# A change to a kernel

A Trainium2 kernel in Tile. Each change is traced through the code before it is run; then its result is given, and at the end why.

## The inputs

From the reference program:

~~~python
D_MODEL = 1024
BATCH = 1
SEQ = 256
DEPTH = 2
CTX_LEN = 256
GRID_W = 64
N_HEADS = 8
HEAD_DIM = 64
V_DIM = 2 * HEAD_DIM
QK_W = N_HEADS * 2 * HEAD_DIM
ATTN_WIDTH = N_HEADS * V_DIM
N_FGROUPS = 4
FGROUP_DIM = 128
FOURIER_WIDTH = N_FGROUPS * FGROUP_DIM
F_OFF = 2 * QK_W + ATTN_WIDTH
G_OFF = F_OFF + FOURIER_WIDTH
IN_WIDTH = G_OFF + 2 * D_MODEL
D_FF = 2816
AXIS_DIM = HEAD_DIM // 2
ROPE_BASE = 10000.0
Q_BLOCK = 128
N_MOD = 9
EPS = 1e-6
DEPTH_2 = 1
HEAD_DIM_A = 64
WIDTH_A = D_MODEL // 2
N_HEADS_A = WIDTH_A // HEAD_DIM_A
HEAD_DIM_B = 64
WIDTH_B = D_MODEL // 2
N_HEADS_B = WIDTH_B // HEAD_DIM_B
CONV_K = 5
CHUNK = 64
N_DIR = 2
N_GROUPS = 4
EXPERTS_PER_GROUP = 8
N_EXPERTS = N_GROUPS * EXPERTS_PER_GROUP
TOP_K = 2
D_EXPERT = D_MODEL // 4
N_MOD_2 = 6
NEG_INF = -1e30
SPLIT_WIDTHS = (3 * WIDTH_A, WIDTH_A, 2 * N_DIR * N_HEADS_A,
                2 * WIDTH_B, WIDTH_B, WIDTH_B, 2 * N_DIR * N_HEADS_B, 2 * D_MODEL)
D_IN = sum(SPLIT_WIDTHS)
def setup_inputs(seed=0):
    out = dict(first_inputs(seed))
    for name, value in second_inputs(seed + 1).items():
        if name != "x":
            out[name + "_2"] = value
    return out
def setup_inputs(seed=0):
    import zlib
    import numpy as np
    out = dict(_drawn_inputs(seed))
    spreads = {}
    factors = {'b_mod': 3.855,
     'b_gate': 8.0,
     'lam_params': 3.078,
     'subln_g': 2.938,
     'ada_b_2': 4.746,
     'norm_mix_g_2': 8.0,
     'norm_ffn_g_2': 8.0,
     'gdn_norm_g_2': 8.0,
     'mlstm_i_bias_2': 64.0,
     'mlstm_f_bias_2': 3.054,
     'mlstm_norm_g_2': 64.0,
     'final_norm_g_2': 8.107}
    for name, (base, spread) in spreads.items():
        noise = np.random.default_rng([zlib.crc32(name.encode()), seed]).standard_normal(out[name].shape)
        drawn = base * np.exp(spread * noise) if base else spread * noise
        out[name] = __import__('jax').numpy.asarray(drawn.astype(out[name].dtype))
    for name, factor in factors.items():
        out[name] = (out[name] * factor).astype(out[name].dtype)
    return out
~~~

## The kernel

This version passes the check below. Parts that the changes do not touch are left out, as marked.

~~~python
import math
from contextlib import ExitStack
import numpy as np
import concourse.bass as bass
import concourse.tile as tile
from concourse import mybir
F32 = mybir.dt.float32
F32R = mybir.dt.float32r
AF = mybir.ActivationFunctionType
OP = mybir.AluOpType
AX = mybir.AxisListType
PSUM = bass.MemoryType.PSUM
BF16 = mybir.dt.bfloat16
I32 = mybir.dt.int32
NE, CAP = 32, 64
BIG = -3.0e38
D = 1024
NK = D // 128
T = 512
S = 256
DFF = 2816
EPS = 1e-6
CTX, LAT = 0, 1
BOTH = slice(0, T)
LATS = slice(S, T)
def f32(ap):
    return ap.bitcast(F32)
class Kernel:
    def __init__(self, ctx, tc, A, NW=4, NTMP=6):
        self.tc, self.nc, self.A = tc, tc.nc, A
        e = ctx.enter_context
        self.cp = e(tc.tile_pool(name="const", bufs=1))
        self.wp = e(tc.tile_pool(name="w", bufs=NW))
        self.tp = e(tc.tile_pool(name="tmp", bufs=NTMP))
        self.pp = e(tc.tile_pool(name="ps", bufs=8, space=PSUM))
        nc = self.nc
        self.ident = self.cp.tile([128, 128], F32, name="ident")
# ... lines 38 to 40 left out
        self.ones = self.cp.tile([128, 128], F32, name="ones")
        nc.vector.memset(self.ones, 1.0)
        self.eps = self.cp.tile([128, 2], F32, name="eps")
        nc.vector.memset(self.eps[:, 0:1], EPS)
        nc.vector.memset(self.eps[:, 1:2], 4 * EPS)
        self.sel8 = self.cp.tile([128, 8], F32, name="sel8")
# ... lines 47 to 50 left out
    def block(self, n, nch):
        st = ExitStack()
        self.act = st.enter_context(self.tc.tile_pool(name=f"act{n}", bufs=nch))
        self.bp = st.enter_context(self.tc.tile_pool(name=f"blk{n}", bufs=1))
        return st
    def ch(self, dt=F32, name="ch"):
        return self.act.tile([128, T], dt, tag="ch", name=name)
    def tmp(self, dt=F32, name="t"):
        return self.tp.tile([128, T], dt, tag="t", name=name)
    def hf(self, dt=F32, name="h", w=S):
        return self.tp.tile([128, S + 4], dt, tag="h", name=name, bufs=12)[:, :w]
    def ps(self, name="ps"):
        return self.pp.tile([128, T], F32, tag="ps", name=name, bufs=4)
    def pa(self, name="pa"):
        return self.pp.tile([128, T], F32, tag="pa", name=name, bufs=4)
    def columns(self, parts, name):
# ... lines 67 to 74 left out
        pt = self.ps("pcol")
        nc.tensor.matmul(pt[:, :n], rows[:n, :128], self.ident[:n, :n], start=True, stop=True)
        out = self.cp.tile([128, n], F32, name=name)
        nc.vector.tensor_copy(out, pt[:, :n])
        return out
    def wraw(self, name="wraw"):
        return self.wp.tile([128, NK, 256], F32, tag="raw", name=name, bufs=3)
    def weights(self, src, k0, nk, c0, ncol=256, nsplit=2):
        nc = self.nc
        raw = self.wraw()[:, :nk, :ncol]
        hi = self.wp.tile([128, NK, 256], F32R, tag="w", name="whi")[:, :nk, :ncol]
        lo = self.wp.tile([128, NK, 256], F32R, tag="w", name="wlo")[:, :nk, :ncol]
        nc.sync.dma_start(raw, src[k0 * 128:(k0 + nk) * 128, c0:c0 + ncol].rearrange("(k p) c -> p k c", p=128))
        st = (nk + nsplit - 1) // nsplit
        for a in range(0, nk, st):
            b = min(nk, a + st)
            nc.scalar.copy(hi[:, a:b], raw[:, a:b])
            nc.vector.tensor_tensor(lo[:, a:b], raw[:, a:b], f32(hi[:, a:b]), op=OP.subtract)
        return hi, lo
    def mm3(self, ps, w, u, first, last):
        nc = self.nc
        (wh, wl), (uh, ul) = w, u
        nc.tensor.matmul(ps, wh, uh, start=first, stop=False)
        nc.tensor.matmul(ps, wh, ul, start=False, stop=False)
        nc.tensor.matmul(ps, wl, uh, start=False, stop=last)
    def ada_setup(self, ccols, nstream, name):
        nc = self.nc
        sc = self.cp.tile([128, nstream * NK], F32, name=name + "s")
        nc.scalar.activation(sc, ccols, AF.Silu)
        cm = self.cp.tile([128, NK, 32], F32, name=name)
        nc.vector.memset(cm, 0.0)
        for s in range(nstream):
            nc.vector.tensor_copy(cm[:, :, s], sc[:, s * NK:(s + 1) * NK])
        return cm
    def ada(self, cm, wsrc, i, bias, out):
        nc = self.nc
        acc = self.ps("pada")
        for q in range(4):
            w = self.wraw("wada").rearrange("p (k q) c -> p k (q c)", k=2)
            nc.sync.dma_start(w, wsrc[q * 256:(q + 1) * 256, i * D:(i + 1) * D].rearrange("(k p) c -> p k c", p=128))
            for k in range(2):
                for g in range(4):
                    nc.tensor.matmul(acc[32 * g:32 * g + 32, :256], cm[:, 2 * q + k, :],
                                     w[:, k, g * 256:(g + 1) * 256],
                                     start=(q == 0 and k == 0), stop=(q == 3 and k == 1))
        ev = self.tmp(name="eada")
        nc.scalar.copy(ev[:, :256], acc[:, :256])
        pt = self.ps("pada2")
        for j in range(2):
            nc.tensor.matmul(pt[:, 8 * j:8 * j + 8], ev[:, 128 * j:128 * j + 128], self.sel8, start=True, stop=True)
        for j in range(2):
            nc.vector.tensor_tensor(out[:, j::2, :], pt[:, 8 * j:8 * j + 8].rearrange("p (g s) -> p g s", s=2),
                                    bias[:, j:NK:2].unsqueeze(2).to_broadcast([128, 4, 2]), op=OP.add)
    def rstd(self, x, s, scale=None):
        nc = self.nc
        acc = self.hf(name="sqacc")
        nc.scalar.activation(acc, x[0][s], AF.Square)
        for c in range(1, NK):
            sq = self.hf(name="sq")
            nc.scalar.activation(sq, x[c][s], AF.Square)
            nc.vector.tensor_tensor(acc, acc, sq, op=OP.add)
        pt = self.ps("pst")[:, :S]
        nc.tensor.matmul(pt, self.ones, acc, start=True, stop=True)
        return self.rsqrt(pt, D)
    def rsqrt(self, sums, n, tag="rs", k=1):
# ... lines 140 to 143 left out
        else:
            y = self.tp.tile(sh, F32, tag=tag, name="rs_y", bufs=4)
            t = self.tp.tile(sh, F32, tag=tag, name="rs_t", bufs=4)
# ... lines 147 to 151 left out
    def modulated(self, x, gs, sh, streams):
        nc = self.nc
        r = {s: self.rstd(x, s) for s in streams}
        U = []
        for c in range(NK):
            hi, lo = self.ch(F32R, "uh"), self.ch(F32R, "ul")
            for s in streams:
                sl = slice(s * S, (s + 1) * S)
                t = self.hf(name="ut")
                nc.vector.scalar_tensor_tensor(t, x[c][s], gs[:, c, s:s + 1], r[s], op0=OP.mult, op1=OP.mult)
                nc.scalar.activation(hi[:, sl], t, AF.Identity, bias=sh[:, c, s:s + 1])
                nc.vector.scalar_tensor_tensor(lo[:, sl], t, sh[:, c, s:s + 1], f32(hi[:, sl]),
                                               op0=OP.add, op1=OP.subtract)
            U.append((hi, lo))
        return U
    def scale_cols(self, g, sc, name):
        nc = self.nc
        o = self.cp.tile([128, NK, 2], F32, name=name)
        nc.vector.scalar_tensor_tensor(o, sc, 1.0, g.unsqueeze(2).to_broadcast([128, NK, 2]),
                                       op0=OP.add, op1=OP.mult)
        return o
    def update(self, x, m, ps, gate, streams):
        for s in streams:
            sl = slice(s * S, (s + 1) * S)
            self.nc.vector.scalar_tensor_tensor(x[m][s], ps[:, sl], gate[:, m, s:s + 1], x[m][s],
                                                op0=OP.mult, op1=OP.add)
    def ffn(self, x, U, w_in, w_out, gate, streams):
        nc = self.nc
        sl = BOTH if len(streams) == 2 else LATS
        nchunk = DFF // 128
        for a in range(0, nchunk, 8):
            b = min(a + 8, nchunk)
            H = []
            for j in range(a, b, 2):
                W = [self.weights(w_in, 0, NK, off + j * 128) for off in (0, DFF)]
                P = [self.ps("pab") for _ in range(4)]
                def mms(i, k):
                    wi = W[i // 2]
                    c = (i % 2) * 128
                    self.mm3(P[i][:, sl], [t[:, k, c:c + 128] for t in wi], [t[:, sl] for t in U[k]],
                             k == 0, k == NK - 1)
                if j == 0:
                    for k in range(NK):
                        for i in range(4):
                            mms(i, k)
                else:
                    for i in (0, 2, 1, 3):
                        for k in range(NK):
                            mms(i, k)
                for i in range(2):
                    t = self.tmp(name="silu")
                    nc.scalar.activation(t[:, sl], P[i][:, sl], AF.Silu)
                    nc.vector.tensor_tensor(t[:, sl], t[:, sl], P[2 + i][:, sl], op=OP.mult)
                    hi, lo = self.ch(F32R, "hh"), self.ch(F32R, "hl")
                    nc.scalar.copy(hi[:, sl], t[:, sl])
                    nc.vector.tensor_tensor(lo[:, sl], t[:, sl], f32(hi[:, sl]), op=OP.subtract)
                    H.append((hi, lo))
            for c in range(4):
                w = self.weights(w_out, a, b - a, c * 256)
                for i in range(2):
                    p = self.ps("py")
                    for k in range(b - a):
                        self.mm3(p[:, sl], [t[:, k, i * 128:(i + 1) * 128] for t in w], [t[:, sl] for t in H[k]],
                                 k == 0, k == b - a - 1)
                    self.update(x, 2 * c + i, p, gate, streams)
    def load_x(self, ctx=True):
        nc = self.nc
        x = [(self.bp.tile([128, S], F32, name=f"xc{c}") if ctx else None, self.cp.tile([128, S], F32, name=f"xl{c}")) for c in range(NK)]
        rows = []
        for s, src in ((CTX, self.A["ctx"]), (LAT, self.A["x"])):
            for t in range(2):
                hs = [self.ch(name="xin") for _ in range(2)]
                for h in range(2):
                    nc.sync.dma_start(hs[h], src[0, t * 128:(t + 1) * 128, h * 512:(h + 1) * 512])
                rows.append(hs)
        for c in range(NK):
            p = self.ps("px")
            for t in range(4):
                nc.tensor.transpose(p[:, t * 128:(t + 1) * 128], rows[t][c // 4][:, (c % 4) * 128:(c % 4) * 128 + 128],
                                    self.ident)
            for s in range(0 if ctx else 1, 2):
                nc.scalar.copy(x[c][s], p[:, s * S:(s + 1) * S])
        return x
    def mixer_consts(self):
        nc = self.nc
        self.hcol = self.bp.tile([128, 8, 32], F32, name="hcol")
        nc.vector.memset(self.hcol, 0.0)
        for h in range(8):
            nc.vector.memset(self.hcol[:, h, h:h + 1], 1.0)
    def lam(self, l, lam_init):
        nc = self.nc
        lp = self.tmp(name="lp")
        src = self.A["lam_params"][l]
        nc.sync.dma_start(lp[:, :256], bass.AP(tensor=src.tensor, offset=src.offset, ap=[[0, 128], [1, 256]]))
        s = self.bp.tile([128, 4], F32, name=f"lam{l}")
# ... lines 247 to 251 left out
        nc.vector.tensor_tensor(s[:, 2:3], s[:, 0:1], s[:, 1:2], op=OP.subtract)
        nc.vector.tensor_scalar(s[:, 3:4], s[:, 2:3], float(lam_init), None, op0=OP.add)
        return s[:, 3:4]
    def gemm_t(self, src, U, nk, c0, nchunk, sl, done, first=False):
        for m in range(0, nchunk, 2):
            w = self.weights(src, 0, nk, c0 + m * 128)
            P = [self.ps("pg") for _ in range(2)]
            def mms(i, k):
                self.mm3(P[i][:, sl], [t[:, k, i * 128:(i + 1) * 128] for t in w], U[k], k == 0, k == nk - 1)
            if first and m == 0:
                for k in range(nk):
                    for i in range(2):
                        mms(i, k)
                for i in range(2):
                    done(m + i, P[i])
            else:
                for i in range(2):
                    for k in range(nk):
                        mms(i, k)
                    done(m + i, P[i])
            yield
    def gemm_rows(self, src, U, c0, ncol, toks, done, first=False):
        for c in range(0, ncol, 256):
            w = self.weights(src, 0, NK, c0 + c)
            P = {}
            def mms(t, k):
                u = [x[:, t * 128:(t + 1) * 128] for x in U[k]]
                self.mm3r(P[t], u, [x[:, k, :] for x in w], k == 0, k == NK - 1)
            if first and c == 0:
                for t in toks:
                    P[t] = self.ps("pr")[:, :256]
                for k in range(NK):
                    for t in toks:
                        mms(t, k)
                for t in toks:
                    done(t, c, P[t])
            else:
                for t in toks:
                    P[t] = self.ps("pr")[:, :256]
                    for k in range(NK):
                        mms(t, k)
                    done(t, c, P[t])
    def mm3r(self, ps, u, w, first, last):
        nc = self.nc
        (uh, ul), (wh, wl) = u, w
        nc.tensor.matmul(ps, uh, wh, start=first, stop=False)
        nc.tensor.matmul(ps, uh, wl, start=False, stop=False)
        nc.tensor.matmul(ps, ul, wh, start=False, stop=last)
    def split(self, src, sl, name):
        nc = self.nc
        hi, lo = self.ch(F32R, name + "h"), self.ch(F32R, name + "l")
        nc.scalar.copy(hi[:, sl], src)
        nc.vector.tensor_tensor(lo[:, sl], src, f32(hi[:, sl]), op=OP.subtract)
        return hi, lo
    def attend(self, h, Q, K, V, lam, q0, nkeys, out):
        nc = self.nc
        nkt = nkeys // 128
        P = []
        st = self.tp.tile([128, 8], F32, tag="st", name="st", bufs=8)
# ... lines 311 to 315 left out
        E = []
# ... lines 317 to 335 left out
    def mixer(self, x, U, l, last, lam_init, gcol, bg, gate, fill=lambda: None):
        nc, A = self.nc, self.A
        w = A["w_in"][l]
        qstreams = (LAT,) if last else (CTX, LAT)
        qsl = LATS if last else BOTH
        lam = self.lam(l, lam_init)
        gc = self.cp.tile([128, 1], F32, name=f"subg{l}")
        nc.vector.tensor_scalar(gc, gcol, float(1.0 - lam_init), None, op0=OP.mult)
        hb = self.cp.tile([128, 16], F32, name=f"hb{l}")
        nc.vector.tensor_scalar(hb, bg, 0.5, None, op0=OP.mult)
        hgate = self.cp.tile([128, NK, 2], F32, name=f"hgate{l}")
        nc.vector.tensor_scalar(hgate, gate, 0.5, None, op0=OP.mult)
        rope = self.bp.tile([128, T], F32, tag="rope", name="rope")
        nc.sync.dma_start(rope, A["rope"])
        cos, sin = rope[:, :S], rope[:, S:]
        Q, K = [], []
        cut = lambda X: [(a[:, qsl], b[:, qsl]) for a, b in X]
        UQ = cut(U)
        def qk(dst, streams, sc):
            def done(m, p):
                t = self.ch(name="qk")
                dst.append(t)
                if CTX in streams:
                    nc.scalar.activation(t[:, :S], p[:, :S], AF.Copy, scale=sc)
                r = self.tmp(name="rp")
                nc.scalar.activation(r[:, :S], p[:, LATS], AF.Copy, scale=sc)
                nc.vector.stream_shuffle(r[:, S:], r[:, :S], mask=[i ^ 16 for i in range(32)])
                nc.vector.tensor_tensor(t[:, LATS], r[:, :S], cos, op=OP.mult)
                nc.vector.tensor_tensor(r[:, S:], r[:, S:], sin, op=OP.mult)
                nc.vector.tensor_tensor(t[:, LATS], t[:, LATS], r[:, S:], op=OP.add)
            return done
        def pair(m):
            for _ in self.gemm_t(w, UQ, NK, m * 256, 2, qsl, qk(Q, qstreams, 0.125)):
                pass
            for _ in self.gemm_t(w, U, NK, 1024 + m * 256, 2, BOTH, qk(K, (CTX, LAT), 1.0)):
                pass
        V = [[self.ch(name="v") for _ in range(2)] for _ in range(4)]
        def vdone(t, c, p):
            nc.scalar.copy(V[t][c // 512][:, c % 512:c % 512 + 256], p)
        self.gemm_rows(w, U, 2048, 1024, range(4), vdone, first=True)
        Fr = {}
        def fdone(t, c, p):
            if c == 0:
                Fr[t] = self.ch(name="f")
            nc.scalar.copy(Fr[t][:, c:c + 256], p)
# ... lines 381 to 387 left out
        Y = [(self.ch(F32R, "yh"), self.ch(F32R, "yl")) for _ in range(4)]
# ... lines 389 to 402 left out
        GA, GF = [], []
        def gdone(dst, m0):
            def done(m, p):
                t = self.ch(name="gate")
                nc.scalar.activation(t[:, qsl], p[:, qsl], AF.Tanh, bias=hb[:, m0 + m:m0 + m + 1], scale=0.5)
                dst.append(t)
            return done
        def frdone(m, p):
            nc.vector.scalar_tensor_tensor(GF[m][:, qsl], GF[m][:, qsl], 1.0, p[:, qsl], op0=OP.add, op1=OP.mult)
        for _ in self.gemm_t(w, UQ, NK, 4608, 8, qsl, gdone(GF, 8)):
            pass
        for _ in self.gemm_t(A["w_four_out"][l], cut(Y), 4, 0, 8, qsl, frdone):
            pass
        O, ends = [], []
        pst = self.pa("pst")
        pair(1)
        def head_done(h, o):
            sq = self.tmp(name="sqo")
            nc.scalar.activation(sq[:, qsl], o[:, qsl], AF.Square)
            ends.append(nc.tensor.matmul(pst[:32, qsl], self.hcol[:, h, :], sq[:, qsl], start=(h == 0), stop=(h == 7)))
            if h in (1, 3):
                pair(2 + h // 2)
        prev = None
        for h in range(8):
            o = self.ch(name="o")
            O.append(o)
            for s in qstreams:
                for q0 in (s * S, s * S + 128):
                    u = self.attend(h, Q, K, V, lam, q0, T if s == LAT else S, o[:, q0:q0 + 128])
                    next(u)
                    if prev:
                        next(prev[0], None)
                        if prev[1] is not None:
                            head_done(*prev[1])
                    prev = (u, (h, o) if (s, q0) == (LAT, S + 128) else None)
        next(prev[0], None)
        head_done(*prev[1])
        fill()
        gates = self.gemm_t(w, UQ, NK, 3584, 8, qsl, gdone(GA, 0))
        for h in (3, 3, 5, 7):
            with self.tc.issue_after(ends[h].ins):
                next(gates)
        R = {s: self.rsqrt(pst[:32, s * S:(s + 1) * S], 128) for s in qstreams}
        ON = []
# ... lines 447 to 454 left out
        M = []
        def adone(m, p):
            t = self.tmp(name="mg")
            nc.vector.scalar_tensor_tensor(t[:, qsl], GA[m][:, qsl], 1.0, p[:, qsl], op0=OP.add, op1=OP.mult)
            nc.vector.tensor_tensor(t[:, qsl], t[:, qsl], GF[m][:, qsl], op=OP.add)
            M.append(self.split(t[:, qsl], qsl, "mg"))
        for _ in self.gemm_t(A["w_attn_out"][l], cut(ON), NK, 0, 8, qsl, adone, first=True):
            pass
        def odone(m, p):
            self.update(x, m, p, hgate, qstreams)
        for _ in self.gemm_t(A["w_o"][l], cut(M), NK, 0, 8, qsl, odone, first=True):
            pass
    def pair(self, dt=F32, name="pr"):
        return self.ch(dt, name).rearrange("p (a b) -> p a b", a=2)
    def tpair(self, dt=F32, name="tpr"):
        return self.tmp(dt, name).rearrange("p (a b) -> p a b", a=2)
    def sums(self, X, scale=None):
        nc = self.nc
        acc = self.hf(name="sqacc")
        for c in range(NK):
            sq = acc if c == 0 else self.hf(name="sq")
            nc.scalar.activation(sq, X[c], AF.Square, scale=1.0 if scale is None else scale[:, c:c + 1])
            if c:
                nc.vector.tensor_tensor(acc, acc, sq, op=OP.add)
        pt = self.ps("pst")[:, :S]
        nc.tensor.matmul(pt, self.ones, acc, start=True, stop=True)
        return pt
    def modulate2(self, X, r, gs, sh):
        nc = self.nc
        U = []
# ... lines 485 to 493 left out
        return U
    def final_and_mod(self, X, fg, gs, sh):
        nc = self.nc
        p1 = self.sums(X)
        p2 = self.sums(X, fg)
        r1 = self.rsqrt(p1, D)
        s2 = self.hf(name="s2")
        nc.vector.tensor_tensor(s2, p2, r1, op=OP.mult)
        nc.vector.tensor_tensor(s2, s2, r1, op=OP.mult)
        r2 = self.rsqrt(s2, D)
        for c in range(NK):
            nc.vector.scalar_tensor_tensor(X[c], X[c], fg[:, c:c + 1], r1, op0=OP.mult, op1=OP.mult)
        return self.modulate2(X, r2, gs, sh)
    def block2_consts(self):
        nc, A = self.nc, self.A
        c = self.bp
        self.scanm = c.tile([128, 2, S], F32, name="scanm")
        nc.sync.dma_start(self.scanm, A["scanm"])
        self.lvl = c.tile([128, 7, 2, 128], BF16, name="lvl")
        for l in range(0, 7, 2):
            n = min(2, 7 - l)
            t = self.tmp(name="lvlt").rearrange("p (l d c) -> p l d c", l=2, d=2)
            nc.sync.dma_start(t[:, :n], A["lvl"][:, l:l + n])
            nc.vector.tensor_copy(self.lvl[:, l:l + n], t[:, :n])
        self.blk = c.tile([128, 128], F32, name="blk")
        nc.sync.dma_start(self.blk, A["blk"])
        self.blk2 = c.tile([128, 2], F32, name="blk2")
        nc.sync.dma_start(self.blk2, A["blk2"])
        self.selm = c.tile([64, 2, 64], F32, name="selm")
        nc.sync.dma_start(self.selm, A["selm"])
        gp = c.tile([64, 4], F32, name="gatep")
        nc.vector.memset(gp, 0.0)
        nc.sync.dma_start(gp[:, 1:2], A["gsign"])
        for d in range(2):
            for r, n in ((16 * d, "gdn_dt_bias_2"), (32 + 16 * d, "mlstm_i_bias_2"), (40 + 16 * d, "mlstm_f_bias_2")):
                nc.sync.dma_start(gp[r:r + 8, 0:1], A[n][0, d].unsqueeze(1))
            nc.sync.dma_start(gp[16 * d:16 * d + 8, 2:3], A["gdn_a_log_2"][0, d].unsqueeze(1))
        nc.scalar.activation(gp[:, 2:3], gp[:, 2:3], AF.Exp)
        nc.vector.tensor_scalar(gp[:, 2:3], gp[:, 2:3], -1.0, None, op0=OP.mult)
        self.gatep = gp
    def gate_rows(self, U):
        nc, A = self.nc, self.A
        w_in = A["w_in_2"][0]
        raw = self.wraw()[:, :, :64]
        hi = self.wp.tile([128, NK, 256], F32R, tag="w", name="whi")[:, :, :64]
        lo = self.wp.tile([128, NK, 256], F32R, tag="w", name="wlo")[:, :, :64]
        for i, c0 in enumerate((2048, 4128)):
            nc.sync.dma_start(raw[:, :, 32 * i:32 * i + 32], w_in[:, c0:c0 + 32].rearrange("(k p) c -> p k c", p=128))
        nc.scalar.copy(hi, raw)
        nc.vector.tensor_tensor(lo, raw, f32(hi), op=OP.subtract)
# ... lines 544 to 547 left out
        sp, zz = (self.bp.tile([64, S], F32, name="g_" + n) for n in ("sp", "zz"))
# ... lines 549 to 577 left out
        cols = []
        for n, src in (("beta", y), ("im", ii), ("em", lf)):
# ... lines 580 to 582 left out
            o = self.bp.tile([128, 2, 64], F32, name="c_" + n)
# ... lines 584 to 599 left out
    def decay(self, row, src, d, bias):
# ... lines 601 to 603 left out
        E = self.tmp(name="E")
# ... lines 605 to 613 left out
        for jt, sl in full:
# ... lines 615 to 619 left out
    def products(self, KT, QT, hp, want):
        nc = self.nc
        out = []
        for X in want:
            p = self.ps("pkk")
            for jt in range(2):
                nc.tensor.matmul(p[:, jt * S:(jt + 1) * S], KT[hp, jt * 128:(jt + 1) * 128], X[hp, :], start=True, stop=True)
            out.append(p)
        return out
    def gdn_prep(self, h, kT, qT, sp, beta):
# ... lines 630 to 635 left out
        P = []
        bt = self.ch(name="Bt").rearrange("p (a b) -> p a b", b=128)
        off = self.tp.tile([128, 2, 128], F32, tag="off", name="off", bufs=3)
# ... lines 639 to 653 left out
    def inverses(self, Bs):
        nc = self.nc
        def mk(n):
            return self.bp.tile([128, 4, 128], F32, tag="iv", name=n, bufs=7)
        def mask(l, flip):
            m = self.lvl[:, l] if not flip else self.lvl[:, l, ::-1]
            return m.unsqueeze(2).to_broadcast([128, 2, 2, 128])
        def bank(n):
            return self.pa(n).rearrange("p (a b) -> p a b", b=128)
        four = lambda a: a.rearrange("p (d j) b -> p d j b", d=2)
        n = range(len(Bs))
        XT, X, R = [None for _ in n], [None for _ in n], [None for _ in n]
# ... lines 666 to 694 left out
    def gdn_out(self, h, state, XT, V, sqn, OA):
        nc = self.nc
        P, _, off = state
        hc = slice(64 * h, 64 * h + 64)
        W = self.tp.tile([128, 2, 2, 64], F32, tag="W", name="W", bufs=3)
# ... lines 700 to 707 left out
        r = self.tp.tile([128, 2, 64], F32, tag="Wr", name="Wr", bufs=3)
# ... lines 709 to 722 left out
    def mlstm_head(self, h, kT, qT, V, zz, im, em, OB):
# ... lines 724 to 739 left out
        dn = self.tp.tile([128, 2, 2], F32, tag="dn", name="dn", bufs=4)
        t = self.tp.tile([128, 2, 64], F32, tag="Wr", name="mt", bufs=3)
# ... lines 742 to 750 left out
    def head_norm(self, O, center):
        nc = self.nc
        for it in range(2):
            o = O[:, it]
            st = self.tp.tile([128, 8], F32, tag="hn", name="hn", bufs=6)
# ... lines 756 to 761 left out
            ss = self.tp.tile([128, 8], F32, tag="hn", name="hn", bufs=6)
            nc.vector.tensor_reduce(ss, sq, axis=AX.X, op=OP.add)
            r = self.rsqrt(ss, 64, tag="hn2")
            nc.vector.tensor_tensor(o, o, r.unsqueeze(2).to_broadcast([128, 8, 64]), op=OP.mult)
    def gated_t(self, O, gcols, gate, name, sig):
        nc = self.nc
        out = []
# ... lines 769 to 785 left out
    def mixer2(self, X, U, cw, mw, gA, gB, gate, more=lambda: None):
        nc, A = self.nc, self.A
        w = A["w_in_2"][0]
        sl = slice(0, S)
        sp, zz, (beta, im, em) = self.gate_rows(U)
        half = self.bp.tile([128, 16], F32, name="halves")
# ... lines 792 to 794 left out
        gate, gB, gA = half[:, 0:NK], half[:, 8:12], half[:, 12:13]
        def conv_group(c0, n, wc, name):
            out = []
            def done(m, p):
                if m % 2 == 0:
                    out.append(self.pair(name=name))
                self.conv(p[:, :S], [wc[:, k, m:m + 1] for k in range(5)], out[-1][:, m % 2])
            for _ in self.gemm_t(w, U, NK, c0, n, sl, done, first=(name == "ak")):
                pass
            return [o[:, a] for o in out for a in range(2)]
# ... lines 805 to 821 left out
        sqn = self.bp.tile([128, 2, 8], F32, name="sqn")
# ... lines 823 to 825 left out
        V = [self.ch(name="V") for _ in range(2)]
# ... lines 827 to 833 left out
        Vb = [self.bp.tile([128, 8, 65], F32, name=f"Vb{i}") for i in range(2)]
        for it in range(2):
            nc.gpsimd.memset(Vb[it][:, :, 64:65], 1.0)
        def bvdone(t, c, p):
            nc.scalar.copy(Vb[t][:, c // 64:c // 64 + 4, :64], p.rearrange("p (h c) -> p h c", h=4))
        self.gemm_rows(w, U, 3104, 512, range(2), bvdone)
        late = {}
        def tdone(name, silu=False):
            lst = late.setdefault(name, [])
            def done(m, p):
                if m % 2 == 0:
                    lst.append(self.pair(name=name))
                t = lst[-1][:, m % 2]
                nc.scalar.activation(t, p[:, :S], AF.Tanh, scale=0.5)
                if silu:
                    nc.vector.scalar_tensor_tensor(t, t, 1.0, p[:, :S], op0=OP.add, op1=OP.mult)
            return done
        def chain():
            for m in range(0, 16, 2):
                yield from self.gemm_t(w, U, NK, 4160 + m * 128, 2, sl, tdone("mg%d" % m))
            for m in range(0, 4, 2):
                yield from self.gemm_t(w, U, NK, 3616 + m * 128, 2, sl, tdone("bo%d" % m))
            for m in range(0, 4, 2):
                yield from self.gemm_t(w, U, NK, 1536 + m * 128, 2, sl, tdone("az%d" % m, True))
        fill = chain()
        OA = self.bp.tile([128, 2, 8, 64], F32, name="OA")
        OB = self.bp.tile([128, 2, 8, 64], F32, name="OB")
        for c in range(4):
            hs = (2 * c, 2 * c + 1)
            st = [self.gdn_prep(h, aK[c], aQ[c], sp, beta) for h in hs]
            XT = self.inverses([t[1] for t in st])
# ... lines 865 to 874 left out
        for _ in fill:
            pass
        flat = lambda n, cnt: [late["%s%d" % (n, m)][0][:, a] for m in range(0, cnt, 2) for a in range(2)]
        GA = self.gated_t(OA, [gA] * 4, flat("az", 4), "ga", False)
        GB = self.gated_t(OB, [gB[:, c:c + 1] for c in range(4)], flat("bo", 4), "gb", True)
        mg = flat("mg", 16)
        def adone(m, p):
            nc.vector.scalar_tensor_tensor(mg[m], mg[m], 1.0, p[:, :S], op0=OP.add, op1=OP.mult)
        for _ in self.gemm_t(A["w_branch_a_2"][0], GA, 4, 0, 8, sl, adone):
            pass
        Y = []
        def bdone(m, p):
            if m % 2 == 0:
                Y.append((self.pair(F32R, "yh"), self.pair(F32R, "yl")))
            hi, lo = Y[-1]
            a = m % 2
            t = self.hf(name="yt")
            nc.vector.scalar_tensor_tensor(t, mg[8 + m], 1.0, p[:, :S], op0=OP.add, op1=OP.mult)
            nc.vector.tensor_tensor(t, t, mg[m], op=OP.add)
            nc.scalar.copy(hi[:, a], t)
            nc.vector.tensor_tensor(lo[:, a], t, f32(hi[:, a]), op=OP.subtract)
        for _ in self.gemm_t(A["w_branch_b_2"][0], GB, 4, 0, 8, sl, bdone):
            pass
        YU = [(h[:, a], l[:, a]) for h, l in Y for a in range(2)]
        def odone(m, p):
            nc.vector.scalar_tensor_tensor(X[m], p[:, :S], gate[:, m:m + 1], X[m], op0=OP.mult, op1=OP.add)
        for _ in self.gemm_t(A["w_out_2"][0], YU, NK, 0, 8, sl, odone, first=True):
            pass
    def rows_of(self, parts, dt, name):
        nc = self.nc
        out = []
# ... lines 906 to 916 left out
    def wsl(self, dt=F32, name="ws"):
        return self.tp.tile([128, 2], F32, tag="ws", name=name, bufs=3)
    def moe_w(self, dt=F32, name="wm"):
        n = self.moe_n
        self.moe_n += 1
        n %= 7 + self.nwx
        if n < 3:
            return self.wraw("wm").rearrange("p k c -> p (k c)")
        if n < 7:
            return self.wp.tile([128, 2048], F32, tag="w", name="wm")
        return self.bp.tile([128, 2048], F32, tag="wx", name="wm", bufs=self.nwx)
    def first_of(self, out, x, m, wts, n):
        nc = self.nc
        v = self.tp.tile([128, 2], F32, tag="r2", name="fv", bufs=8)
        nc.vector.tensor_tensor(out, x, m.unsqueeze(2).to_broadcast([128, 2, n]), op=OP.is_equal)
        nc.vector.tensor_tensor(out, out, wts[:, :n].unsqueeze(1).to_broadcast([128, 2, n]), op=OP.mult)
        nc.vector.tensor_reduce(v, out, axis=AX.X, op=OP.max)
        nc.vector.tensor_tensor(out, out, v.unsqueeze(2).to_broadcast([128, 2, n]), op=OP.is_equal)
    def route(self, U):
        nc, A = self.nc, self.A
        raw = self.bp.tile([128, NK, 36], F32, name="rw")
        nc.sync.dma_start(raw[:, :, 0:4], A["router_group_2"][0].rearrange("(k p) c -> p k c", p=128))
        nc.sync.dma_start(raw[:, :, 4:36], A["router_expert_2"][0].rearrange("(k p) c -> p k c", p=128))
        hi, lo = (self.bp.tile([128, NK, 36], F32R, name="rw" + n) for n in "hl")
        nc.scalar.copy(hi, raw)
        nc.vector.tensor_tensor(lo, raw, f32(hi), op=OP.subtract)
# ... lines 943 to 946 left out
        b = lambda sh, n: self.bp.tile([128] + sh, F32, name="r_" + n)
        small = lambda n: self.tp.tile([128, 2], F32, tag="r2", name=n, bufs=8)
# ... lines 949 to 954 left out
        gm, gs = small("gm"), b([2], "gs")
# ... lines 956 to 959 left out
        nc.vector.tensor_reduce(gs, ge, axis=AX.X, op=OP.add)
# ... lines 961 to 978 left out
        nc.vector.tensor_tensor(w1, w1, gs, op=OP.mult)
# ... lines 980 to 986 left out
        for dst, src in ((self.comb, cw), (self.sel, o1)):
# ... lines 988 to 999 left out
        nr = self.tp.tile([128, 4], F32, tag="nr", name="nr", bufs=1)
# ... lines 1001 to 1005 left out
        self.rounds = self.bp.tile([128, 1], I32, name="rounds")
# ... lines 1007 to 1009 left out
    def moe_round(self, RH, RL, xr, gt2, T_):
        nc, A = self.nc, self.A
        wg, wu, wd = A["w_gate_2"][0], A["w_up_2"][0], A["w_down_2"][0]
        Y = [[T_(self.pa, "py%d%d" % (it, h)) for h in range(2)] for it in range(2)]
        for q in range(0, NE, 4):
            OH = T_(self.ch, "oh", F32R).rearrange("p (t e s) -> p t e s", t=2, e=4)
# ... lines 1016 to 1020 left out
            HG = []
# ... lines 1022 to 1043 left out
            for a in range(2):
                es = (q + 2 * a, q + 2 * a + 1)
                GU = []
# ... lines 1047 to 1054 left out
                WD = []
# ... lines 1056 to 1096 left out
    def moe(self, X, gs, sh, gate, gfin, out):
# ... lines 1098 to 1101 left out
        U = self.modulate2(X, r, gs, sh)
        self.route(U)
        RH = self.rows_of([f32(u[0]) for u in U], F32R, "rh")
        RL = self.rows_of([f32(u[1]) for u in U], F32R, "rl")
# ... lines 1106 to 1119 left out
        def fixed(f, name, dt=F32):
            if name not in kept:
                kept[name] = f(name) if f in (self.ps, self.pa) else f(dt, name=name)
            return kept[name]
# ... lines 1124 to 1128 left out
        for it in range(2):
            st = self.tp.tile([128, 4], F32, tag="fin", name="fin", bufs=2)
# ... lines 1131 to 1139 left out
    def run(self, out):
        nc, tc, A = self.nc, self.tc, self.A
        r2 = lambda ap: ap.rearrange("(r p) -> r p", p=128)
        cols = lambda lo, n, t: t[:, lo:lo + n]
# ... lines 1144 to 1150 left out
        mod = [[self.cp.tile([128, NK, 2], F32, name=f"mod{l}_{i}") for i in range(9)] for l in range(3)]
        def ada(l, *ids):
            for i in ids:
                if l < 2:
                    self.ada(cm, A["w_mod"][l], i, bias[l][:, 8 * i:8 * i + 8], mod[l][i])
                else:
                    self.ada(cm2, A["ada_w_2"][0], i, bias2[:, 8 * i:8 * i + 8], mod[2][i])
# ... lines 1158 to 1161 left out
        bg = [cols(96, 16, p1), cols(112, 16, p1)]
        p2 = self.columns([r2(A["ada_b_2"][0]), r2(A["c_2"][0]), r2(A["norm_mix_g_2"][0]), r2(A["norm_ffn_g_2"][0]),
                           r2(A["final_g"]), A["subln_g"], r2(A["mlstm_norm_g_2"][0])], "p2")
# ... lines 1165 to 1168 left out
        gA = self.cp.tile([128, 1], F32, name="gA")
        for i in range(2):
            nc.sync.dma_start(gA[64 * i:64 * i + 64], A["gdn_norm_g_2"][0].unsqueeze(1))
        def normed(l, i, streams, fill):
            gs = self.scale_cols(ng[l][:, 8 * i:8 * i + 8], mod[l][3 * i + 1], f"gs{l}_{i}")
            U = self.modulated(x, gs, mod[l][3 * i], streams)
            for f in fill:
                ada(*f)
            return U
        def half_gate(l, i):
            hg = self.cp.tile([128, NK, 2], F32, name=f"hg{l}_{i}")
            nc.vector.tensor_scalar(hg, mod[l][3 * i + 2], 0.5, None, op0=OP.mult)
            return hg
        both, lat = (CTX, LAT), (LAT,)
        for l in range(2):
            last = l == 1
            lam_init = 0.8 - 0.6 * math.exp(-0.3 * l)
            U = normed(l, 0, both, [(l, 2, 3, 4)])
            self.ffn(x, U, A["ffn_w_in"][l, 0], A["ffn_w_out"][l, 0], half_gate(l, 0), both)
            U = normed(l, 1, both, [(l, 5, 6)])
            self.mixer(x, U, l, last, lam_init, cols(80 + l, 1, p2), bg[l], mod[l][5],
                       lambda: ada(l, 7, 8))
            U = normed(l, 2, lat if last else both, [(l + 1, 0, 1)])
            self.ffn(x, U, A["ffn_w_in"][l, 1], A["ffn_w_out"][l, 1], half_gate(l, 2), lat if last else both)
        b1.close()
        X = [t[1] for t in x]
        b2 = self.block(2, 33)
        self.block2_consts()
        gs = self.scale_cols(cols(56, 8, p2), mod[2][1], "gs2_0")
        U = self.final_and_mod(X, cols(72, 8, p2), gs[:, :, 0], mod[2][0][:, :, 0])
        ada(2, 2, 3)
        self.mixer2(X, U, cols(0, 60, p3).rearrange("p (k m) -> p k m", k=5), cols(60, 40, p3).rearrange("p (k m) -> p k m", k=5),
                    gA, cols(82, 4, p2), mod[2][2][:, :, 0], lambda: ada(2, 4, 5))
        b2.close()
        b3 = self.block(3, 32)
        gs = self.scale_cols(cols(64, 8, p2), mod[2][4], "gs2_1")
        self.moe(X, gs[:, :, 0], mod[2][3][:, :, 0], mod[2][5][:, :, 0], A["final_norm_g_2"], out)
        b3.close()
# ... lines 1207 to 1247 left out
def shape_constants3():
    f = np.float32
    down8 = np.broadcast_to(np.arange(8, 0, -1, dtype=f), (128, 8)).copy()
    j, i = np.arange(128)[:, None], np.arange(128)[None]
    return dict(down8=down8, before=(j < i).astype(f))
def constants():
    return dict(**shape_constants(), **shape_constants2(), **shape_constants3())
def build(tc, A, out):
    with ExitStack() as ctx:
        Kernel(ctx, tc, A).run(out)
_INS = [
# ... lines 1259 to 1299 left out
def kernel(**inputs):
# ... lines 1301 to 1303 left out
    arrays, A = {}, {}
    data = {n: np.ascontiguousarray(inputs[n]) for n in _INS}
    for n, a in {**data, **constants()}.items():
        arrays[f"in_{n}_dram"] = a
        A[n] = nc.dram_tensor(f"in_{n}_dram", a.shape, mybir.dt.from_np(a.dtype), kind="ExternalInput").ap()
    out = nc.dram_tensor("out_0_dram", (1, S, D), F32, kind="ExternalOutput").ap()
# ... lines 1310 to 1314 left out
~~~

## The check

Each version is built for the chip and then run in the instruction-level simulator with its race detector on. The run must end, and the outputs must be finite and agree with the reference within bounds. A version can fail by a data race, a semaphore race, a deadlock, NaN or inf, wrong values, a read of memory that it has not written, or a refusal by the build. The simulator fills memory that was never written with NaN and refuses most reads of bytes that still belong to an earlier tile. Tile gives a tile its slot at its first write; tiles of one tag take their slots in the order in which the code first writes them, while other ready work may be reordered; a deadlock over slots is found when the kernel is built.

## Change 1, to the kernel above

~~~diff
--- before.py
+++ after.py
@@ -108,7 +108,7 @@
         return cm
     def ada(self, cm, wsrc, i, bias, out):
         nc = self.nc
-        acc = self.ps("pada")
+        acc = self.pa("pada")
         for q in range(4):
             w = self.wraw("wada").rearrange("p (k q) c -> p k (q c)", k=2)
             nc.sync.dma_start(w, wsrc[q * 256:(q + 1) * 256, i * D:(i + 1) * D].rearrange("(k p) c -> p k c", p=128))
@@ -119,7 +119,7 @@
                                      start=(q == 0 and k == 0), stop=(q == 3 and k == 1))
         ev = self.tmp(name="eada")
         nc.scalar.copy(ev[:, :256], acc[:, :256])
-        pt = self.ps("pada2")
+        pt = self.pa("pada2")
         for j in range(2):
             nc.tensor.matmul(pt[:, 8 * j:8 * j + 8], ev[:, 128 * j:128 * j + 128], self.sel8, start=True, stop=True)
         for j in range(2):
@@ -151,18 +151,17 @@
         return y
     def modulated(self, x, gs, sh, streams):
         nc = self.nc
-        r = {s: self.rstd(x, s) for s in streams}
-        U = []
-        for c in range(NK):
-            hi, lo = self.ch(F32R, "uh"), self.ch(F32R, "ul")
-            for s in streams:
-                sl = slice(s * S, (s + 1) * S)
+        U = [(self.ch(F32R, "uh"), self.ch(F32R, "ul")) for _ in range(NK)]
+        for s in streams:
+            sl = slice(s * S, (s + 1) * S)
+            r = self.rstd(x, s)
+            for c in range(NK):
+                hi, lo = U[c]
                 t = self.hf(name="ut")
-                nc.vector.scalar_tensor_tensor(t, x[c][s], gs[:, c, s:s + 1], r[s], op0=OP.mult, op1=OP.mult)
+                nc.vector.scalar_tensor_tensor(t, x[c][s], gs[:, c, s:s + 1], r, op0=OP.mult, op1=OP.mult)
                 nc.scalar.activation(hi[:, sl], t, AF.Identity, bias=sh[:, c, s:s + 1])
                 nc.vector.scalar_tensor_tensor(lo[:, sl], t, sh[:, c, s:s + 1], f32(hi[:, sl]),
                                                op0=OP.add, op1=OP.subtract)
-            U.append((hi, lo))
         return U
     def scale_cols(self, g, sc, name):
         nc = self.nc
@@ -175,7 +174,9 @@
             sl = slice(s * S, (s + 1) * S)
             self.nc.vector.scalar_tensor_tensor(x[m][s], ps[:, sl], gate[:, m, s:s + 1], x[m][s],
                                                 op0=OP.mult, op1=OP.add)
-    def ffn(self, x, U, w_in, w_out, gate, streams):
+    def parts(self, streams):
+        return [slice(s * S, (s + 1) * S) for s in streams]
+    def ffn(self, x, U, w_in, w_out, gate, streams, fill=lambda: None):
         nc = self.nc
         sl = BOTH if len(streams) == 2 else LATS
         nchunk = DFF // 128
@@ -184,20 +185,23 @@
             H = []
             for j in range(a, b, 2):
                 W = [self.weights(w_in, 0, NK, off + j * 128) for off in (0, DFF)]
+                if j % 4 == 2 or j == nchunk - 2:
+                    fill()
                 P = [self.ps("pab") for _ in range(4)]
-                def mms(i, k):
+                def mms(i, k, sl):
                     wi = W[i // 2]
                     c = (i % 2) * 128
                     self.mm3(P[i][:, sl], [t[:, k, c:c + 128] for t in wi], [t[:, sl] for t in U[k]],
                              k == 0, k == NK - 1)
                 if j == 0:
-                    for k in range(NK):
-                        for i in range(4):
-                            mms(i, k)
+                    for p in self.parts(streams):
+                        for k in range(NK):
+                            for i in range(4):
+                                mms(i, k, p)
                 else:
                     for i in (0, 2, 1, 3):
                         for k in range(NK):
-                            mms(i, k)
+                            mms(i, k, sl)
                 for i in range(2):
                     t = self.tmp(name="silu")
                     nc.scalar.activation(t[:, sl], P[i][:, sl], AF.Silu)
@@ -208,12 +212,14 @@
                     H.append((hi, lo))
             for c in range(4):
                 w = self.weights(w_out, a, b - a, c * 256)
-                for i in range(2):
-                    p = self.ps("py")
-                    for k in range(b - a):
-                        self.mm3(p[:, sl], [t[:, k, i * 128:(i + 1) * 128] for t in w], [t[:, sl] for t in H[k]],
-                                 k == 0, k == b - a - 1)
-                    self.update(x, 2 * c + i, p, gate, streams)
+                tail = b == nchunk and c == 3
+                P = [self.ps("py") for _ in range(2)]
+                for p in self.parts(streams) if tail else [sl]:
+                    for i in range(2):
+                        for k in range(b - a):
+                            self.mm3(P[i][:, p], [t[:, k, i * 128:(i + 1) * 128] for t in w], [t[:, p] for t in H[k]],
+                                     k == 0, k == b - a - 1)
+                        self.update(x, 2 * c + i, P[i], gate, [s for s in streams if p in (sl, slice(s * S, (s + 1) * S))])
     def load_x(self, ctx=True):
         nc = self.nc
         x = [(self.bp.tile([128, S], F32, name=f"xc{c}") if ctx else None, self.cp.tile([128, S], F32, name=f"xl{c}")) for c in range(NK)]
@@ -252,22 +258,28 @@
         nc.vector.tensor_tensor(s[:, 2:3], s[:, 0:1], s[:, 1:2], op=OP.subtract)
         nc.vector.tensor_scalar(s[:, 3:4], s[:, 2:3], float(lam_init), None, op0=OP.add)
         return s[:, 3:4]
-    def gemm_t(self, src, U, nk, c0, nchunk, sl, done, first=False):
+    def gemm_t(self, src, U, nk, c0, nchunk, sl, done, first=False, tail=()):
         for m in range(0, nchunk, 2):
             w = self.weights(src, 0, nk, c0 + m * 128)
             P = [self.ps("pg") for _ in range(2)]
-            def mms(i, k):
-                self.mm3(P[i][:, sl], [t[:, k, i * 128:(i + 1) * 128] for t in w], U[k], k == 0, k == nk - 1)
+            def mms(i, k, sl):
+                self.mm3(P[i][:, sl], [t[:, k, i * 128:(i + 1) * 128] for t in w], [t[:, sl] for t in U[k]], k == 0, k == nk - 1)
             if first and m == 0:
                 for k in range(nk):
                     for i in range(2):
-                        mms(i, k)
+                        mms(i, k, sl)
                 for i in range(2):
                     done(m + i, P[i])
+            elif tail and m == nchunk - 2:
+                for p in tail:
+                    for i in range(2):
+                        for k in range(nk):
+                            mms(i, k, p)
+                        done(m + i, P[i], p)
             else:
                 for i in range(2):
                     for k in range(nk):
-                        mms(i, k)
+                        mms(i, k, sl)
                     done(m + i, P[i])
             yield
     def gemm_rows(self, src, U, c0, ncol, toks, done, first=False):
@@ -280,11 +292,12 @@
             if first and c == 0:
                 for t in toks:
                     P[t] = self.ps("pr")[:, :256]
-                for k in range(NK):
-                    for t in toks:
-                        mms(t, k)
-                for t in toks:
-                    done(t, c, P[t])
+                for ts in (0, 1), (2, 3):
+                    for k in range(NK):
+                        for t in ts:
+                            mms(t, k)
+                    for t in ts:
+                        done(t, c, P[t])
             else:
                 for t in toks:
                     P[t] = self.ps("pr")[:, :256]
@@ -349,8 +362,6 @@
         nc.sync.dma_start(rope, A["rope"])
         cos, sin = rope[:, :S], rope[:, S:]
         Q, K = [], []
-        cut = lambda X: [(a[:, qsl], b[:, qsl]) for a, b in X]
-        UQ = cut(U)
         def qk(dst, streams, sc):
             def done(m, p):
                 t = self.ch(name="qk")
@@ -365,7 +376,7 @@
                 nc.vector.tensor_tensor(t[:, LATS], t[:, LATS], r[:, S:], op=OP.add)
             return done
         def pair(m):
-            for _ in self.gemm_t(w, UQ, NK, m * 256, 2, qsl, qk(Q, qstreams, 0.125)):
+            for _ in self.gemm_t(w, U, NK, m * 256, 2, qsl, qk(Q, qstreams, 0.125)):
                 pass
             for _ in self.gemm_t(w, U, NK, 1024 + m * 256, 2, BOTH, qk(K, (CTX, LAT), 1.0)):
                 pass
@@ -409,9 +420,9 @@
             return done
         def frdone(m, p):
             nc.vector.scalar_tensor_tensor(GF[m][:, qsl], GF[m][:, qsl], 1.0, p[:, qsl], op0=OP.add, op1=OP.mult)
-        for _ in self.gemm_t(w, UQ, NK, 4608, 8, qsl, gdone(GF, 8)):
+        for _ in self.gemm_t(w, U, NK, 4608, 8, qsl, gdone(GF, 8)):
             pass
-        for _ in self.gemm_t(A["w_four_out"][l], cut(Y), 4, 0, 8, qsl, frdone):
+        for _ in self.gemm_t(A["w_four_out"][l], Y, 4, 0, 8, qsl, frdone):
             pass
         O, ends = [], []
         pst = self.pa("pst")
@@ -438,7 +449,7 @@
         next(prev[0], None)
         head_done(*prev[1])
         fill()
-        gates = self.gemm_t(w, UQ, NK, 3584, 8, qsl, gdone(GA, 0))
+        gates = self.gemm_t(w, U, NK, 3584, 8, qsl, gdone(GA, 0))
         for h in (3, 3, 5, 7):
             with self.tc.issue_after(ends[h].ins):
                 next(gates)
@@ -458,11 +469,11 @@
             nc.vector.scalar_tensor_tensor(t[:, qsl], GA[m][:, qsl], 1.0, p[:, qsl], op0=OP.add, op1=OP.mult)
             nc.vector.tensor_tensor(t[:, qsl], t[:, qsl], GF[m][:, qsl], op=OP.add)
             M.append(self.split(t[:, qsl], qsl, "mg"))
-        for _ in self.gemm_t(A["w_attn_out"][l], cut(ON), NK, 0, 8, qsl, adone, first=True):
+        for _ in self.gemm_t(A["w_attn_out"][l], ON, NK, 0, 8, qsl, adone, first=True):
             pass
-        def odone(m, p):
-            self.update(x, m, p, hgate, qstreams)
-        for _ in self.gemm_t(A["w_o"][l], cut(M), NK, 0, 8, qsl, odone, first=True):
+        def odone(m, p, part=None):
+            self.update(x, m, p, hgate, [s for s in qstreams if part in (None, slice(s * S, (s + 1) * S))])
+        for _ in self.gemm_t(A["w_o"][l], M, NK, 0, 8, qsl, odone, first=True, tail=self.parts(qstreams) if not last else ()):
             pass
     def pair(self, dt=F32, name="pr"):
         return self.ch(dt, name).rearrange("p (a b) -> p a b", a=2)
@@ -1169,12 +1180,13 @@
         gA = self.cp.tile([128, 1], F32, name="gA")
         for i in range(2):
             nc.sync.dma_start(gA[64 * i:64 * i + 64], A["gdn_norm_g_2"][0].unsqueeze(1))
-        def normed(l, i, streams, fill):
+        def normed(l, i, streams):
             gs = self.scale_cols(ng[l][:, 8 * i:8 * i + 8], mod[l][3 * i + 1], f"gs{l}_{i}")
-            U = self.modulated(x, gs, mod[l][3 * i], streams)
-            for f in fill:
-                ada(*f)
-            return U
+            return self.modulated(x, gs, mod[l][3 * i], streams)
+        queue = [(0, i) for i in range(2, 9)] + [(1, i) for i in range(9)] + [(2, i) for i in range(6)]
+        def more():
+            if queue:
+                ada(*queue.pop(0))
         def half_gate(l, i):
             hg = self.cp.tile([128, NK, 2], F32, name=f"hg{l}_{i}")
             nc.vector.tensor_scalar(hg, mod[l][3 * i + 2], 0.5, None, op0=OP.mult)
@@ -1183,22 +1195,20 @@
         for l in range(2):
             last = l == 1
             lam_init = 0.8 - 0.6 * math.exp(-0.3 * l)
-            U = normed(l, 0, both, [(l, 2, 3, 4)])
-            self.ffn(x, U, A["ffn_w_in"][l, 0], A["ffn_w_out"][l, 0], half_gate(l, 0), both)
-            U = normed(l, 1, both, [(l, 5, 6)])
-            self.mixer(x, U, l, last, lam_init, cols(80 + l, 1, p2), bg[l], mod[l][5],
-                       lambda: ada(l, 7, 8))
-            U = normed(l, 2, lat if last else both, [(l + 1, 0, 1)])
-            self.ffn(x, U, A["ffn_w_in"][l, 1], A["ffn_w_out"][l, 1], half_gate(l, 2), lat if last else both)
+            U = normed(l, 0, both)
+            self.ffn(x, U, A["ffn_w_in"][l, 0], A["ffn_w_out"][l, 0], half_gate(l, 0), both, more)
+            U = normed(l, 1, both)
+            self.mixer(x, U, l, last, lam_init, cols(80 + l, 1, p2), bg[l], mod[l][5])
+            U = normed(l, 2, lat if last else both)
+            self.ffn(x, U, A["ffn_w_in"][l, 1], A["ffn_w_out"][l, 1], half_gate(l, 2), lat if last else both, more)
         b1.close()
         X = [t[1] for t in x]
         b2 = self.block(2, 33)
         self.block2_consts()
         gs = self.scale_cols(cols(56, 8, p2), mod[2][1], "gs2_0")
         U = self.final_and_mod(X, cols(72, 8, p2), gs[:, :, 0], mod[2][0][:, :, 0])
-        ada(2, 2, 3)
         self.mixer2(X, U, cols(0, 60, p3).rearrange("p (k m) -> p k m", k=5), cols(60, 40, p3).rearrange("p (k m) -> p k m", k=5),
-                    gA, cols(82, 4, p2), mod[2][2][:, :, 0], lambda: ada(2, 4, 5))
+                    gA, cols(82, 4, p2), mod[2][2][:, :, 0])
         b2.close()
         b3 = self.block(3, 32)
         gs = self.scale_cols(cols(64, 8, p2), mod[2][4], "gs2_1")
~~~

### Trace

1. The hunks, in order.
   - `ada`: `acc` and `pt` move from tag "ps" to tag "pa" (4 banks each in pool "ps").
   - `modulated`: the stream loop becomes the outer loop. All 16 `ch` handles are made first, and `rstd` runs per stream.
   - `ffn`: gains `parts` and `fill`. `fill()` runs after the weights of some `j`. At `j == 0` the matmuls run per half bank.
   - `ffn` output: two "py" tiles per `c`. The last `c` runs per stream, with a filtered `update`.
   - `gemm_t`: slices `U[k]` itself and gains `tail`.
   - `gemm_rows`: the first pass goes in token pairs `(0, 1), (2, 3)`.
   - `mixer`: `cut` and `UQ` go. `odone` takes a `part`.
   - `run`: `normed` loses its fills. A `queue` of (l, i) pairs is drained by `more`, which goes only to the two `ffn` calls per layer. The lambda arguments in the calls of `mixer` and `mixer2` are dropped, and so is `ada(2, 2, 3)`.

2. `ada` on "pa". `acc[32 * g:32 * g + 32, :256]` uses four quadrants of one bank. Each quadrant has its own start at `q == 0 and k == 0`. The Trainium skill's PSUM page says that the clear covers the bank on the quadrants written, so the four groups do not clear each other. `pt` has two single-matmul groups at columns 0-7 and 8-15. The second clears only bits, and nothing accumulates afterwards. Operands and readers (ScalarE, VectorE) are legal for PSUM. Inside `ffn` no other "pa" tile is requested, so four slots suffice.

3. `modulated`. `hi[:, sl]` and `lo[:, sl]` for s=0, c=0..7 are written first, then s=1. A slot is given at first write, so the order is uh0, ul0, ..., uh7, ul7, the same count of 16 as before. `r` is one live tile per stream instead of two. With lat alone, only columns 256-511 are written, and `ffn` reads `LATS` only. This closes.

4. `ffn` at `j == 0`. For p=(0,256), k=0..7 and i=0..3, start falls at k=0 and the group ends at k=7. Then p=(256,512) starts in the same four banks and clears the bits of the whole bank. Does the ctx half lose data? Only bits are cleared, and no matmul writes the ctx half after that. Silu then reads finished values.

5. `ffn` tail. At `b == 22`, c=3, for p=ctx: `P[0]`, update of ctx, `P[1]`, update of ctx, then lat. The filter `p in (sl, slice(...))`: with both streams, p=ctx matches only s=0 and p=lat only s=1. For non-tail p=`BOTH`=sl, both match. With lat alone, p equals `LATS`, so s=1. Each x half is updated once. VectorE reads a bank that TensorE writes next. Bank-level dependencies serialise the pair, so no collision follows.

6. `gemm_t`. `[t[:, sl] for t in U[k]]` equals the former `cut` for `U`, `Y`, `ON` and `M`: `cut` applied the same two-dimensional slice to them. In `mixer2`, `sl` is 0..256. `YU` entries are `h[:, a]`, 256 wide, so the slice is the whole. `modulate2` and `gated_t` are partly left out, so their widths are not shown. The tail case in `odone` filters by part as in step 5. With `last`, `tail=()` takes the ordinary branch.

7. `gemm_rows`. The call in `mixer` with `first=True` has `toks` range(4), so `P[0..3]` all exist. The printed call in `mixer2` has no `first`. Another call there may lie in omitted lines and cannot be judged.

8. The queue count. `fill()` runs when `j % 4 == 2 or j == 20`: j = 2, 6, 10, 14, 18, 20, so 6 per `ffn`. The queue holds 7 + 9 + 6 = 22 entries, and four `ffn` calls offer 24 trips. All entries are drained.

9. Who needs each entry, and when? First `ffn`, l=0, pops (0,2) to (0,7). Second pops (0,8) and (1,0) to (1,4). Third pops (1,5) to (1,8), (2,0), (2,1). Fourth pops (2,2) to (2,5).
   - `normed(0, 1)` needs 3 and 4: done.
   - The mixer gate `mod[0][5]`: done.
   - `normed(0, 2)` needs 6 and 7: done.
   - `normed(1, 0)` needs (1,0) and (1,1), and `half_gate(1, 0)` needs (1,2): done.
   - `half_gate(1, 2)` needs (1,8): done in the third.
   - Block 2 needs (2,0) to (2,5): done.

10. The two remaining gates. The call is `self.ffn(x, U, A["ffn_w_in"][l, 0], A["ffn_w_out"][l, 0], half_gate(l, 0), both, more)`. Python evaluates `half_gate(0, 0)` as an argument, before `ffn` starts. It issues `nc.vector.tensor_scalar(hg, mod[l][3 * i + 2], 0.5, None, op0=OP.mult)` with `mod[0][2]`. Who wrote `mod[0][2]` by then?

11. Before the change, `normed(l, 0, both, [(l, 2, 3, 4)])` ran `ada(0, 2)` ahead of `half_gate(0, 0)`. That fill is removed. The replacement is the head of the queue, (0,2), popped by `more` at j=2 of `ffn`, so later in the code than the read. Lines 1158 to 1161 are omitted but unaltered. The removed fill was what computed entry 2, and the queue starting at 2 agrees with only entries 0 and 1 being made beforehand. No printed line writes `mod[0][2]` earlier.

12. Does Tile repair this? Dependencies follow program order. The read comes first, so the later `ada` write of `mod[0][2]` waits on the read, not the reverse. The tile has no slot at that moment either, since a slot comes at first write. The read therefore meets a never-written tile, on every schedule.

13. The same happens at `half_gate(0, 2)`: it needs `mod[0][8]`, which is the seventh entry, while only six were popped by the first `ffn`. `ada(0, 8)` comes at j=2 of the second `ffn`, after the argument was evaluated.

14. Weighing. The arithmetic of half banks, filters and slots closes. The certain fault is the eager `half_gate(0, 0)` on `mod[0][2]`, then `half_gate(0, 2)` on `mod[0][8]`. A NaN in x would follow through `update`, but the unwritten read comes first. A builder refusal of a tile without a slot is a lesser possibility. The forecast is a read of never-written memory.

Verdict before the run: it reads memory that it has not written, or goes out of bounds (chance of passing: 4 in 100).

### Result

The version read memory that it had not written, or went out of bounds.

~~~text
RuntimeError: Attempt to read data for sbuf tensor mod0_2_206 (id: 41) accessed memory that's uninitialized
~~~

## Trying a fix

Steps 10 to 13 found it: `mod0_2` in the message is `mod[0][2]`, read by the eager `half_gate(0, 0)`; `mod[0][8]` is the same slip. The gate must be read after its `fill()`, so `ffn` should build it just before its first update.

~~~diff
--- before.py
+++ after.py
@@ -211,4 +211,6 @@
                     nc.vector.tensor_tensor(lo[:, sl], t[:, sl], f32(hi[:, sl]), op=OP.subtract)
                     H.append((hi, lo))
+            if a == 0:
+                gate = gate()
             for c in range(4):
                 w = self.weights(w_out, a, b - a, c * 256)
@@ -1197,9 +1199,9 @@
             lam_init = 0.8 - 0.6 * math.exp(-0.3 * l)
             U = normed(l, 0, both)
-            self.ffn(x, U, A["ffn_w_in"][l, 0], A["ffn_w_out"][l, 0], half_gate(l, 0), both, more)
+            self.ffn(x, U, A["ffn_w_in"][l, 0], A["ffn_w_out"][l, 0], lambda: half_gate(l, 0), both, more)
             U = normed(l, 1, both)
             self.mixer(x, U, l, last, lam_init, cols(80 + l, 1, p2), bg[l], mod[l][5])
             U = normed(l, 2, lat if last else both)
-            self.ffn(x, U, A["ffn_w_in"][l, 1], A["ffn_w_out"][l, 1], half_gate(l, 2), lat if last else both, more)
+            self.ffn(x, U, A["ffn_w_in"][l, 1], A["ffn_w_out"][l, 1], lambda: half_gate(l, 2), lat if last else both, more)
         b1.close()
         X = [t[1] for t in x]
~~~

Before the gate is built, `fill()` has run at j=2 and j=6. The first `ffn` has then popped (0,2), the second (0,8); the other two gates were written in earlier calls. Each gate is built once, in the same constant tile, so no space is added. The remaining risk is a fault that the unwritten read hid in the half-bank groups or the per-stream updates; their arithmetic closes on the printed lines. Chance of passing: 88 in 100.

The patched version passed the check.

The run confirms that the order is cured: the simulator finds all four gates written before they are read; the patched version was not run on a chip. No order is added beyond write before read, and no part of the change is given up. Another place is `run`: one `ada(0, 2)` before the first `ffn`, with `queue` starting at 3, would serve both readers, but would take that entry out of the fills.

## Why change 1 failed

Outside a run-time loop, a read takes its value only from writes that stand earlier in the code. Tile makes a later write wait for the read and never turns the two round. The rule comes from program order and from Python, which evaluates an argument before the body of the call. Before the change, the fills of `normed` protected the read. On a chip the gate would be computed from whatever bytes the slot held, so nothing would make the result right (not run).

The trace in hindsight. The forecast was right. Steps 10 and 11 decided it: the eager argument and the removed fill. Step 12's dependency argument agrees with the message. Step 13's second fault, `mod[0][8]`, is real by the printed queue: six pops end at `(0, 7)`. The run stopped before it, and the patched version mends each with a lambda of its own.

The count of six fills per `ffn` in step 8 and the pops in step 9 recount correctly. The result settles step 14's doubt about a builder refusal: the version was built, and the read failed in the simulator. The message speaks of accessed memory, so step 12's remark that the tile has no slot did not come to bear. Step 11 leaned on omitted lines before `normed`; the message confirms that they do not write entry 2.

To carry over. When work that fills a tile is moved from before a call into a callback run inside it, check every argument of that call that already reads the tile, and count the callback's trips up to each read.
